# A change to a kernel

A Trainium2 kernel in raw Bass. Each change is traced through the code before it is run; then its result is given, and at the end why.

## The inputs

From the reference program:

~~~python
D_MODEL = 1024
BATCH = 1
SEQ = 256
DEPTH = 2
ATTN_HEADS = 8
HEAD_DIM = 64
ATTN_WIDTH = ATTN_HEADS * HEAD_DIM
POOL_WINDOWS = (2, 4, 8, 16)
POOL_GROUPS = len(POOL_WINDOWS)
POOL_GROUP_DIM = 64
POOL_WIDTH = POOL_GROUPS * POOL_GROUP_DIM
HGRN_HEADS = 4
HGRN_HEAD_DIM = 64
HGRN_WIDTH = HGRN_HEADS * HGRN_HEAD_DIM
MIX_WIDTH = ATTN_WIDTH + POOL_WIDTH + HGRN_WIDTH
SPLIT_SIZES = (ATTN_WIDTH, ATTN_WIDTH, ATTN_WIDTH, POOL_WIDTH, HGRN_WIDTH, HGRN_WIDTH, HGRN_WIDTH, HGRN_WIDTH)
IN_WIDTH = sum(SPLIT_SIZES)
D_FF = 2816
MOBA_BLOCK = 256
MOBA_TOPK = 3
MOBA_Q_CHUNK = 64
HGRN_CHUNK = 64
ROPE_THETA = 10000.0
EPS = 1e-6
NEG_INF = -1e30
LB_FLOOR = 1e-20
kernel_name = 'hybrid_moba_pool_hgrn2_macaron'
_drawn_inputs = setup_inputs
def setup_inputs(seed: int = 0) -> dict:
    key = jax.random.key(seed)
    ks = jax.random.split(key, 18)
    f32 = jnp.float32
    def normal(k, shape, scale):
        return jax.random.normal(k, shape, f32) * scale
    def gain(k, shape):
        return 1.0 + 0.05 * jax.random.normal(k, shape, f32)
    return {
        'x': normal(ks[0], (BATCH, SEQ, D_MODEL), 1.0),
        'ffn1_norm': gain(ks[1], (DEPTH, D_MODEL)),
        'ffn1_w_gate': normal(ks[2], (DEPTH, D_MODEL, D_FF), D_MODEL ** -0.5),
        'ffn1_w_up': normal(ks[3], (DEPTH, D_MODEL, D_FF), D_MODEL ** -0.5),
        'ffn1_w_down': normal(ks[4], (DEPTH, D_FF, D_MODEL), D_FF ** -0.5),
        'mix_norm': gain(ks[5], (DEPTH, D_MODEL)),
        'w_in': normal(ks[6], (DEPTH, D_MODEL, IN_WIDTH), D_MODEL ** -0.5),
        'q_norm': gain(ks[7], (DEPTH, HEAD_DIM)),
        'k_norm': gain(ks[8], (DEPTH, HEAD_DIM)),
        'pool_w': normal(ks[9], (DEPTH, POOL_GROUPS, POOL_GROUP_DIM, POOL_GROUP_DIM), POOL_GROUP_DIM ** -0.5),
        'pool_scale': gain(ks[10], (DEPTH, POOL_WIDTH)),
        'hgrn_lb': normal(ks[11], (DEPTH, HGRN_WIDTH), 0.5),
        'hgrn_out_norm': gain(ks[12], (DEPTH, HGRN_HEAD_DIM)),
        'w_out': normal(ks[13], (DEPTH, MIX_WIDTH, D_MODEL), MIX_WIDTH ** -0.5),
        'ffn2_norm': gain(ks[14], (DEPTH, D_MODEL)),
        'ffn2_w_gate': normal(ks[15], (DEPTH, D_MODEL, D_FF), D_MODEL ** -0.5),
        'ffn2_w_up': normal(ks[16], (DEPTH, D_MODEL, D_FF), D_MODEL ** -0.5),
        'ffn2_w_down': normal(ks[17], (DEPTH, D_FF, D_MODEL), D_FF ** -0.5),
    }
def setup_inputs(seed=0):
    import zlib
    import numpy as np
    out = dict(_drawn_inputs(seed))
    spreads = {}
    factors = {'q_norm': 7.207, 'k_norm': 7.035, 'hgrn_lb': 2.684, 'hgrn_out_norm': 3.417}
    for name, (base, spread) in spreads.items():
        noise = np.random.default_rng([zlib.crc32(name.encode()), seed]).standard_normal(out[name].shape)
        drawn = base * np.exp(spread * noise) if base else spread * noise
        out[name] = jnp.asarray(drawn.astype(out[name].dtype))
    for name, factor in factors.items():
        out[name] = (out[name] * factor).astype(out[name].dtype)
    return out
~~~

## The kernel

This version passes the check below. Parts that the changes do not touch are left out, as marked.

~~~python
from contextlib import ExitStack
import numpy as np
import concourse.bass as bass
from concourse import mybir
from concourse.alu_op_type import AluOpType as ALU
F32 = mybir.dt.float32
F32R = mybir.dt.float32r
BF16 = mybir.dt.bfloat16
I32 = mybir.dt.int32
U16 = mybir.dt.uint16
ACT = mybir.ActivationFunctionType
AX = mybir.AxisListType.X
P = 128
SEQ, D, DEPTH, FF = 256, 1024, 2, 2816
TILES = SEQ // P
KT = D // P
FT = FF // P
HEADS, HD = 8, 64
ATTN = HEADS * HD
POOL_WINDOWS = (2, 4, 8, 16)
POOL, HGRN, HH = 256, 256, 4
IN_WIDTH = 3 * ATTN + POOL + 4 * HGRN
EPS = 1e-6
NEG = -1e30
# ... lines 25 to 41 left out
QF, IG, QA, KA, VA, UP = range(6)
IN_COLS = [(3 * ATTN + POOL, 512), (3 * ATTN + POOL + 512, 512), (0, 512), (512, 512), (1024, 512), (3 * ATTN, POOL)]
LEVELS = [0, 32, 16, 8, 4, 2, 1, 64, 128]
PACKED = 7
LN_SHIFT = 40
BAND0 = P + 16
GU = 0
TR = 2
DN = 4
class Signal:
    def __init__(self, sem, per_layer, start=0):
        self.sem, self.per, self.start = sem, per_layer, start
    def at(self, l, n):
        return l * self.per + (self.start + n)
# ... lines 56 to 62 left out
def bc(ap, axis, shape):
    return ap.unsqueeze(axis).to_broadcast(shape)
def build(nc, a, out):
    ctx = ExitStack()
    with ctx:
        base = (nc.sbuf_base + 31) // 32 * 32
        cursor = [base]
        def place(name, shape, dt=F32, at=None):
            size = int(np.prod(shape[1:])) * {F32: 4, F32R: 4, BF16: 2, I32: 4}[dt]
            if at is None:
                at = cursor[0]
                cursor[0] += (size + 31) // 32 * 32
            return nc.alloc_sbuf_tensor_at(name, shape, dt, offset=at), at
        raw, _ = place("raw", [P, RAW, UNIT])
        whi, _ = place("whi", [P, 2, BLOCK], F32R)
        wlo, _ = place("wlo", [P, 2, BLOCK], F32R)
        x, _ = place("x", [P, TILES, D])
        xn, xn_at = place("xn", [P, TILES, D])
        hT_hi, _ = place("hT_hi", [P, KT, SEQ], F32R)
# ... lines 82 to 93 stand in the diff
        lbf, _ = place("lbf", [P, DEPTH, 2])
        oml, _ = place("oml", [P, DEPTH, 2])
        lbin, _ = place("lbin", [P, 2, DEPTH, 2])
        lbe, _ = place("lbe", [P, 8])
        halfneg, _ = place("halfneg", [P, 8])
        ss, _ = place("ss", [P, TILES, 2])
        var, _ = place("var", [P, TILES])
        rstd, _ = place("rstd", [P, TILES])
        hss, _ = place("hss", [P, 5, 8])
        hvar, _ = place("hvar", [P, 5, 8])
        hrs, _ = place("hrs", [P, 5, 8])
        scl, _ = place("scl", [P, TILES, 8])
        mx, _ = place("mx", [P, TILES, 8])
        nb, _ = place("nb", [P, TILES, 8])
        rows, _ = place("rows", [P, TILES, 8])
        rinv, _ = place("rinv", [P, TILES, 8])
        arena = cursor[0]
        act_hi, _ = place("act_hi", [P, FT, SEQ], F32R)
        act_lo, _ = place("act_lo", [P, FT, SEQ], F32R)
        ffn_end = cursor[0]
        cursor[0] = arena
        fsig, fsig_at = place("fsig", [P, 2 * SEQ])
        small, _ = place("small", [P, 2 * SEQ])
        key, _ = place("key", [P, 2 * SEQ])
        qry, _ = place("qry", [P, 2 * SEQ])
        pc, _ = place("pc", [P, 2 * SEQ])
        dec, _ = place("dec", [P, 2, 2 * SEQ])
        kl, _ = place("kl", [P, 2, 2 * SEQ])
        ql, _ = place("ql", [P, 2, 2 * SEQ])
        sp, _ = place("sp", [P, 8, 64])
        st, _ = place("st", [P, 8, P])
        s128, _ = place("s128", [P, 4, P])
        ig, _ = place("ig", [P, TILES, 512])
        qk, qk_at = place("qk", [P, 2, TILES, 512])
        rtmp, rtmp_at = place("rtmp", [P, 512])
        vv, _ = place("vv", [P, TILES, 512])
        qkT, _ = place("qkT", [P, 2, 4, SEQ])
        pT, _ = place("pT", [P, 2, 512])
        cursor[0] = max(cursor[0], ffn_end)
        assert cursor[0] <= nc.sbuf_usable_end, cursor[0] - nc.sbuf_usable_end
        qf, _ = place("qf", [P, TILES, 512], at=qk_at)
        p0, _ = place("p0", [P, 8, P], at=fsig_at)
        p1, _ = place("p1", [P, 8, SEQ], at=qk_at)
        dT, _ = place("dT", [P, 2, SEQ], at=rtmp_at)
        gs, _ = place("gs", [P, 2 * SEQ], at=xn_at)
        osq, _ = place("osq", [P, 2 * SEQ], at=xn_at + 2048)
        ya, _ = place("ya", [P, TILES, 512], at=xn_at + 4096)
        un, _ = place("un", [P, TILES, POOL], at=xn_at + 4096)
        ps = ctx.enter_context(nc.psum_tensor("ps", [P, 8, 512], F32))
        def signal(name, per, start=0):
            return Signal(ctx.enter_context(nc.semaphore(name)), per, start)
        consts_in = signal("consts_in", 0)
        lb_in = signal("lb_in", 0)
        x_in = [signal(f"x_in{t}", 0) for t in range(TILES)]
        ident_in = signal("ident_in", 0)
        gain_in = signal("gain_in", 3 * 16)
# ... lines 150 to 156 stand in the diff
        hi_ready = signal("hi_ready", UNITS)
        lo_ready = signal("lo_ready", UNITS, RAW)
        unit_used = signal("unit_used", UNITS, 4)
# ... lines 160 to 175 left out
        proj_out = signal("proj_out", 12)
# ... lines 177 to 182 left out
        pc_ready = signal("pc_ready", 1)
# ... lines 184 to 195 left out
        rope_ready = signal("rope_ready", 4)
        qkT_done = signal("qkT_done", 4)
        qkT_out_a = signal("qkT_out_a", 2)
# ... lines 199 to 205 stand in the diff
        yp_hi = signal("yp_hi", 1)
        yp_lo = signal("yp_lo", 1)
        ho_done = signal("ho_done", 1)
        yh_ready = signal("yh_ready", 1)
        yhT_done = signal("yhT_done", 1)
        yh_hi = signal("yh_hi", 1)
        yh_lo = signal("yh_lo", 1)
        pT_done = signal("pT_done", 3)
        pT_a = signal("pT_a", 3)
        pT_v = signal("pT_v", 3)
        pv_done = signal("pv_done", 3)
# ... lines 217 to 224 left out
        def tok(t):
            return slice(t * P, (t + 1) * P)
        def half(n):
            return slice(n * 512, (n + 1) * 512)
# ... lines 229 to 232 left out
        def load_unit(sp_, l, block, h, src, cols, pair=0):
            u = 2 * block + h
            s = u % RAW
            sp_.wait_ge(lo_ready.sem, l * UNITS + pair * 4 + (u + 1))
            plain_wait(sp_)
            for dst, view in src(raw[:, s, 0:cols]):
                sp_.dma_start(dst, view).then_inc(raw_in[s].sem, 16)
        def split_hi(act, l, block, h, cols=UNIT, pair=0):
# ... lines 241 to 245 left out
            act.activation(whi[:, slot(block), at:at + cols], raw[:, s, 0:cols], ACT.Copy).then_inc(hi_ready.sem, 1)
        def split_lo(dve, l, block, h, cols=UNIT, pair=0):
# ... lines 248 to 251 left out
            dve.tensor_tensor(wlo[:, w, at:at + cols], raw[:, u % RAW, 0:cols],
                              whi[:, w, at:at + cols].bitcast(F32), ALU.subtract).then_inc(lo_ready.sem, 1)
# ... lines 254 to 297 left out
        def norm_rows(dve, chain, l, n, t):
            dve.wait_ge(sq_ready.sem, sq_ready.at(l, 2 * n + t + 1))
            chain.step(dve.tensor_scalar(var[:, t:t + 1], ss[:, t, 0:1], ss[:, t, 1:2], 1.0 / D, ALU.add, ALU.mult))
            dve.tensor_scalar(var[:, t:t + 1], var[:, t:t + 1], EPS, None, ALU.add).then_inc(var_ready.sem, 1)
# ... lines 302 to 304 left out
            dve.scalar_tensor_tensor(xn[:, t, :], x[:, t, :], rstd[:, t:t + 1], gain[:, :], ALU.mult,
                                     ALU.mult).then_inc(xn_ready.sem, 1)
# ... lines 307 to 318 left out
        def bank_view(bank, lo=0, n=512, inner=P):
            return ps[:, bank, lo:lo + n].rearrange("p (j t) -> p j t", t=inner)
        def norm_hi(act, l, n, t, bank):
            for g in range(2):
                act.wait_ge(xT_done.sem, xT_done.at(l, 4 * n + 2 * t + g + 1))
                act.activation(hT_hi[:, 4 * g:4 * g + 4, tok(t)], bank_view(bank + g), ACT.Copy).then_inc(hhi_ready.sem, 1)
        def norm_lo(dve, l, n, t, bank):
            for g in range(2):
                dve.wait_ge(hhi_ready.sem, hhi_ready.at(l, 4 * n + 2 * t + g + 1))
                dve.tensor_tensor(hT_lo[:, 4 * g:4 * g + 4, tok(t)], bank_view(bank + g),
                                  hT_hi[:, 4 * g:4 * g + 4, tok(t)].bitcast(F32), ALU.subtract).then_inc(hlo_ready.sem, 1)
        def add_residual(dve, l, stage_no, t, banks, factor):
# ... lines 331 to 335 left out
            for hf in range(2):
                dve.scalar_tensor_tensor(x[:, t, half(hf)], ps[:, banks[t][hf], :], factor, x[:, t, half(hf)], ALU.mult,
                                         ALU.add).then_inc(resid.sem, 1)
# ... lines 339 to 371 left out
        def chunk_hi(act, l, f, c, t, pair=0):
# ... lines 373 to 375 left out
            act.activation(act_hi[:, bass.ds(first, 2), tok(t)], bank_view(TR + t, 0, CHUNK),
                           ACT.Copy).then_inc(ahi_ready.sem, 1)
        def chunk_product(dve, l, f, c, t, pair=0):
            n = idx(f, c, t)
            dve.wait_ge(gate_ready.sem, l * 4 * CHUNKS + pair * 4 + (n + 1))
            dve.tensor_tensor(xn[:, t, 0:CHUNK], xn[:, t, CHUNK:2 * CHUNK], ps[:, GU + t, CHUNK:2 * CHUNK],
                              ALU.mult).then_inc(prod_ready.sem, 1)
        def chunk_lo(dve, l, f, c, t, pair=0):
# ... lines 384 to 386 left out
            dve.tensor_tensor(act_lo[:, bass.ds(first, 2), tok(t)], bank_view(TR + t, 0, CHUNK),
                              act_hi[:, bass.ds(first, 2), tok(t)].bitcast(F32), ALU.subtract).then_inc(alo_ready.sem, 1)
# ... lines 389 to 470 left out
        def proj_products(pe, l, part, t, between=None):
            block = B_IN + part
            width = IN_COLS[part][1]
            if part >= 3:
                pe.wait_ge(proj_out.sem, proj_out.at(l, 2 * (part - 3) + t + 1))
# ... lines 476 to 492 left out
        def proj_wait(eng, l, part, t):
            if t == 0:
                eng.wait_ge(proj_done.sem, proj_done.at(l, part + 1))
            else:
                eng.wait_ge(unit_used.sem, unit_used.at(l, 2 * (B_IN + part) + 2))
        def head_rows(h):
            return slice(64 * (h % 2), 64 * (h % 2) + 64)
        def level_products(pe, l, v):
# ... lines 501 to 504 left out
            if v == PACKED + 1:
                pe.wait_ge(proj_out.sem, proj_out.at(l, 2 * KA + 2))
            plain_wait(pe)
            for h in range(HH):
                r, hh, bank = head_rows(h), h // 2, (TR if v <= PACKED else 0) + h % 2
                ks = (key if b == 0 else kl[:, v % 2, :])[r, hh * SEQ:(hh + 1) * SEQ]
                qs = (qry if b == 0 else ql[:, v % 2, :])[r, hh * SEQ:(hh + 1) * SEQ]
                if b <= 32:
                    for c in range(4):
                        at = (2 * hh + c // 2) * 64
                        mm = pe.matmul(ps[64 * (c % 2):64 * (c % 2) + 64, bank, at:at + 64], ks[:, c * 64:c * 64 + 64],
                                       qs[:, c * 64:c * 64 + 64], start=True, stop=True)
                elif b == 64:
                    for t in range(TILES):
                        at = (2 * hh + t) * 64
                        mm = pe.matmul(ps[0:64, bank, at:at + 64], ks[:, t * P:t * P + 64], qs[:, t * P + 64:(t + 1) * P],
                                       start=True, stop=True)
                else:
                    mm = pe.matmul(ps[:, bank, hh * P:(hh + 1) * P], ks[:, 0:P], qs[:, P:SEQ], start=True, stop=True)
            mm.then_inc(lev_done.sem, 1)
        def s_bank(t, h):
# ... lines 526 to 528 left out
            return (6 if hh < 2 else 2) + par, (hh % 2) * SEQ
        def mix_tensor(pe, l):
            pe.wait_ge(consts_in.sem, 16 * N_CONSTS)
# ... lines 532 to 534 left out
            def qf_transpose():
                pe.wait_ge(proj_out.sem, proj_out.at(l, 2))
                for which in (1, 0):
                    for ft in range(2):
                        for t in range(TILES):
                            mm = pe.transpose(ps[:, TR + which, ft * SEQ + t * P:ft * SEQ + (t + 1) * P],
# ... lines 541 to 544 left out
            for part in (QA, KA, VA, UP):
                for t in range(TILES):
                    proj_products(pe, l, part, t)
                    level_products(pe, l, 2 * (part - QA) + t)
            level_products(pe, l, 8)
            for w in range(2):
                for t in range(TILES):
                    bank = (2, 3, 0, 1)[2 * w + t]
                    pe.wait_ge(rope_ready.sem, rope_ready.at(l, 2 * w + t + 1))
                    if t == 0:
                        pe.wait_ge(lev_out_a.sem, lev_out_a.at(l, w + 1))
# ... lines 556 to 571 stand in the diff
            pe.wait_ge(st_ready.sem, st_ready.at(l, 2))
            for t in range(TILES):
                for h in range(HH):
                    o = ps[:, 1, t * 256 + h * 64:t * 256 + (h + 1) * 64]
                    mm = pe.matmul(o, st[:, 4 * (h % 2) + 2 * (h // 2) + t, :], ig[:, t, h * 64:(h + 1) * 64], start=True,
                                   stop=t == 0)
                    if t == 1:
# ... lines 579 to 613 stand in the diff
            probs_transpose(pe, l, 2)
            y_transpose(pe, l, 0)
            probs_values(pe, l, 2)
            pe.wait_ge(ya_lo.sem, ya_lo.at(l, 1))
            out_products(pe, l, 1, 0, (0,))
            y_transpose(pe, l, 1)
            out_products(pe, l, 1, 0, (1,)).then_inc(dn_done.sem, 1)
            pe.wait_ge(ya_lo.sem, ya_lo.at(l, 2))
            out_products(pe, l, 1, 1, between=lambda: norm_transpose(pe, l, 2, 0, 4))
# ... lines 623 to 626 left out
        def probs_transpose(pe, l, n):
            if n > 0:
                pe.wait_ge(pT_a.sem, pT_a.at(l, n))
                pe.wait_ge(pT_v.sem, pT_v.at(l, n))
            for j in range(8):
                h, kt = batch(n, j)
                src = p0[:, h, :] if n == 0 else p1[:, h, kt * P:(kt + 1) * P]
                mm = pe.transpose(ps[:, 4 + j // 4, (j % 4) * P:(j % 4 + 1) * P], src, ident[:, :])
            mm.then_inc(pT_done.sem, 1)
        def probs_values(pe, l, n):
            pe.wait_ge(pT_a.sem, pT_a.at(l, n + 1))
            pe.wait_ge(pT_v.sem, pT_v.at(l, n + 1))
            for h in (range(8) if n == 0 else range(4 * (n - 1), 4 * n)):
                tiles = 1 if n == 0 else 2
                for kt in range(tiles):
                    j = h if n == 0 else h - 4 * (n - 1) + 4 * kt
                    mm = pe.matmul(ps[:, min(n, 1), h * HD:(h + 1) * HD], pT[:, j // 4, (j % 4) * P:(j % 4 + 1) * P],
                                   vv[:, kt, h * HD:(h + 1) * HD], start=kt == 0, stop=kt == tiles - 1)
            mm.then_inc(pv_done.sem, 1)
# ... lines 646 to 650 left out
        def out_products(pe, l, j, t, halves=(0, 1), between=None):
            block = B_OUT + j
            for h in halves:
                if t == 0:
                    unit_ready(pe, l, block, h)
                for k in range(2):
                    if between and (h, k) == (1, 1):
                        between()
                    at = 2 * h + k
                    kt = at + (4 if j == 0 else 0)
                    mm = products(pe, [ps[:, DN_MIX[t][n], :] for n in range(2)], hT_hi[:, kt, tok(t)],
                                  hT_lo[:, kt, tok(t)], slot(block), [at * D, at * D + 512], j == 0 and at == 0,
                                  j == 1 and at == 3)
                if t == 1:
                    mm.then_inc(unit_used.sem, 1)
            return mm
# ... lines 667 to 669 left out
        def proj_copy(act, l, part, t, dst):
            proj_wait(act, l, part, t)
            act.activation(dst, ps[:, PROJ[part][t], 0:IN_COLS[part][1]], ACT.Copy).then_inc(proj_out.sem, 1)
# ... lines 673 to 677 left out
        def mix_scalar(act, l):
# ... lines 679 to 684 left out
            act.activation(fsig[:, :], ps[:, TR + 1, :], ACT.Sigmoid).then_inc(sig_ready.sem, 1)
# ... lines 686 to 688 left out
            act.wait_ge(proj_out.sem, proj_out.at(l, 4))
# ... lines 690 to 692 left out
            act.activation(fsig[:, :], fsig[:, :], ACT.Ln).then_inc(ln_ready.sem, 1)
# ... lines 694 to 696 left out
            for part in (QA, KA, VA, UP):
                for t in range(TILES):
                    v = 2 * (part - QA) + t
                    if part in (QA, KA):
                        proj_wait(act, l, part, t)
# ... lines 702 to 704 left out
                        act.activation(osq[:, :], ps[:, PROJ[part][t], :], ACT.Square).then_inc(hsq_ready.sem, 1)
                        proj_copy(act, l, part, t, qk[:, part - QA, t, :])
                    elif part == VA:
                        proj_copy(act, l, part, t, vv[:, t, :])
                    else:
                        proj_copy(act, l, part, t, un[:, t, :])
                    if v + 2 <= PACKED + 1:
                        level_decay(act, l, v + 2)
                    if part < UP:
                        split_hi(act, l, B_IN + part + 2, t, unit_cols(B_IN + part + 2))
            act.wait_ge(clear_done.sem, clear_done.at(l, 1))
            act.wait_ge(lev_done.sem, lev_done.at(l, 8))
            act.activation(st[0:64, :, 64:P].rearrange("p (b n) t -> p b n t", b=2),
                           ps[0:64, TR:TR + 2, 0:256].rearrange("p b (n t) -> p b n t", t=64),
                           ACT.Copy).then_inc(lev_out_a.sem, 1)
            act.wait_ge(lev_done.sem, lev_done.at(l, 9))
            act.activation(s128[:, :, :].rearrange("p (b n) t -> p b (n t)", b=2), ps[:, 0:2, 0:256],
                           ACT.Copy).then_inc(lev_out_a.sem, 1)
            for w in range(2):
                act.wait_ge(qkT_done.sem, qkT_done.at(l, 2 * w + 1))
                act.activation(qkT[:, w, :, tok(0)], bank_view((2, 0)[w]), ACT.Copy).then_inc(qkT_out_a.sem, 1)
            def softmax_exp(t, heads):
                for h in heads:
                    bank, at = s_bank(t, h)
                    keys = (t + 1) * P
# ... lines 730 to 756 stand in the diff
            probs_out(1)
            probs_out(2)
            for t in range(TILES):
                act.wait_ge(yaT_done.sem, yaT_done.at(l, t + 1))
                act.activation(hT_hi[:, 0:4, tok(t)], bank_view(t), ACT.Copy).then_inc(ya_hi.sem, 1)
        def mix_vector(dve, chain, l):
            dve.wait_ge(consts_in.sem, 16 * N_CONSTS)
# ... lines 764 to 766 left out
            for ft in range(2):
                cols = slice(ft * SEQ, (ft + 1) * SEQ)
                ins = dve.tensor_scalar(fsig[:, cols], fsig[:, cols], oml_now[:, ft:ft + 1], lbf_now[:, ft:ft + 1],
                                        ALU.mult, ALU.add)
            chain.step(ins)
            chain.step(dve.tensor_scalar(small[:, :], fsig[:, :], 2.0 ** -32, None, ALU.is_lt))
            chain.step(dve.tensor_scalar(dec[:, 0, :], small[:, :], 2.0 ** LN_SHIFT - 1.0, 1.0, ALU.mult, ALU.add))
            dve.tensor_tensor(fsig[:, :], fsig[:, :], dec[:, 0, :], ALU.mult).then_inc(f_ready.sem, 1)
            dve.wait_ge(sig_ready.sem, sig_ready.at(l, 2))
            for ft in range(2):
                cols = slice(ft * SEQ, (ft + 1) * SEQ)
                dve.tensor_scalar(key[:, cols], key[:, cols], oml_now[:, ft:ft + 1], None, ALU.mult)
            dve.scalar_tensor_tensor(qry[:, :], ps[:, TR, :], HD ** -0.5, qry[:, :], ALU.mult,
                                     ALU.mult).then_inc(kq_ready.sem, 1)
# ... lines 781 to 787 stand in the diff
                dve.wait_ge(lev_done.sem, lev_done.at(l, v + 1))
                plain_wait(dve)
                for par in range(2):
                    ins = dve.copy_predicated(sp[:, 4 * par:4 * par + 4, :], bc(levmask[:, v, :], 1, [P, 4, 64]),
                                              bank_view(TR + par, 0, 256, 64))
                ins.then_inc(lev_out.sem, 1)
            def level_factors(v):
                b = LEVELS[v]
                dve.wait_ge(dec_ready.sem, dec_ready.at(l, v))
                if v >= 3:
                    dve.wait_ge(lev_done.sem, lev_done.at(l, v - 1))
                fl, fr = level_halves(dec[:, v % 2, :], b)
                dve.scalar_tensor_tensor(level_halves(kl[:, v % 2, :], b)[0], fl, 1.0, level_halves(key[:, :], b)[0],
                                         ALU.min, ALU.mult)
                dve.scalar_tensor_tensor(level_halves(ql[:, v % 2, :], b)[1], fr, 1.0, level_halves(qry[:, :], b)[1],
                                         ALU.min, ALU.mult).then_inc(kq_ready.sem, 1)
            def head_squares(n):
                nh = 8
                dve.wait_ge(hsq_ready.sem, hsq_ready.at(l, n + 1))
                dve.tensor_reduce(hss[:, n, 0:nh], osq[:, :].rearrange("p (h d) -> p h d", d=HD), AX,
                                  ALU.add).then_inc(hsum_done.sem, 1)
# ... lines 809 to 822 stand in the diff
                dve.wait_ge(qkT_done.sem, qkT_done.at(l, 2 * w + 2))
                dve.tensor_copy(qkT[:, w, :, tok(1)], bank_view((3, 1)[w])).then_inc(qkT_out_v.sem, 1)
            for t in range(TILES):
                dve.wait_ge(hrs_ready.sem, hrs_ready.at(l, t + 1))
                dve.tensor_scalar(scl[:, t, :], hrs[:, t, :], HD ** -0.5, None, ALU.mult)
            def softmax_bias(n):
                t, heads = (0, slice(0, 8)) if n == 0 else (1, slice(4 * n - 4, 4 * n))
                dve.wait_ge(s_done.sem, s_done.at(l, n + 1))
                keys = (t + 1) * P
                for par in range(2):
                    first = heads.start + par
                    dve_in = bank_view(s_bank(t, first)[0], 0, 512, keys)
                    ins = dve.tensor_reduce(mx[:, t, first:heads.stop:2], dve_in, AX, ALU.max)
                chain.step(ins)
                dve.scalar_tensor_tensor(nb[:, t, heads], mx[:, t, heads], -1.0, scl[:, t, heads], ALU.mult,
# ... lines 838 to 868 stand in the diff
                                  bc(rinv[:, t, :], 2, [P, 8, HD]), ALU.mult).then_inc(ya_ready.sem, 1)
            def attention_lo(t):
                dve.wait_ge(ya_hi.sem, ya_hi.at(l, t + 1))
                dve.tensor_tensor(hT_lo[:, 0:4, tok(t)], bank_view(t), hT_hi[:, 0:4, tok(t)].bitcast(F32),
                                  ALU.subtract).then_inc(ya_lo.sem, 1)
            attention_rows(0)
            split_block(split_lo, dve, l, B_OUT + 1)
            probs_out(1)
            probs_out(2)
# ... lines 878 to 880 left out
        def mix_pool(pool, chain, l):
# ... lines 882 to 890 left out
            chain.step(pool.tensor_tensor(g3, g3, ig[:, :, 256:512], ALU.mult))
            gh = gs[:, :].rearrange("p (h d) -> p h d", d=HD)
            pool.tensor_tensor(gh, gh, rgain[:, bass.ds(l, 1), 4, :].to_broadcast([P, 8, HD]), ALU.mult).then_inc(gate_done.sem, 1)
            pool.wait_ge(pc_ready.sem, pc_ready.at(l, 1))
            def level_difference(v):
# ... lines 896 to 898 left out
                src = pc[:, :].rearrange("p (n j) -> p n j", j=2 * b)
                dst = dec[:, v % 2, :].rearrange("p (n j) -> p n j", j=2 * b)
                if b < P:
                    ref = src[:, :, b - 1:b].to_broadcast([P, 2 * SEQ // (2 * b), 2 * b])
                    pool.tensor_tensor(dst, src, ref, ALU.subtract).then_inc(dif_ready.sem, 1)
                else:
                    ref = src[:, :, b - 1:b].to_broadcast([P, 2, b])
                    pool.tensor_tensor(dst[:, :, 0:b], src[:, :, 0:b], ref, ALU.subtract)
                    pool.tensor_copy(dst[:, :, b:2 * b], src[:, :, b:2 * b]).then_inc(dif_ready.sem, 1)
# ... lines 908 to 910 left out
            def rotate(w, t):
                part = QA + w
                head_rstd(2 * w + t)
                pool.wait_ge(proj_out.sem, proj_out.at(l, 2 * part + t + 1))
# ... lines 915 to 924 left out
                pool.tensor_tensor(z, z, tmp, ALU.add).then_inc(rope_ready.sem, 1)
# ... lines 926 to 938 left out
            pool.wait_ge(lev_out.sem, lev_out.at(l, PACKED))
            pool.wait_ge(dif_ready.sem, dif_ready.at(l, 8))
            for c in range(2):
# ... lines 942 to 944 left out
                r = slice(64 * c, 64 * c + 64)
# ... lines 946 to 948 left out
        oml_now, _ = place("oml_now", [P, 2], at=None)
        lbf_now, _ = place("lbf_now", [P, 2])
        pscale_now, _ = place("pscale_now", [P, 2])
        rope_now, _ = place("rope_now", [P, TILES, 4, HD])
        pool_now, _ = place("pool_now", [P, 2, P])
        assert cursor[0] <= nc.sbuf_usable_end, cursor[0] - nc.sbuf_usable_end
        layer_ready = signal("layer_ready", 4)
        poolw_in = signal("poolw_in", 4 * 16)
        def layer_tables(pool, l):
            pool.wait_ge(consts_in.sem, 16 * N_CONSTS)
# ... lines 959 to 961 left out
            for dst, src in ((oml_now, oml), (lbf_now, lbf), (pscale_now, lbin[:, 1])):
                pool.tensor_copy(dst[:, :], src[:, bass.ds(l, 1), :].rearrange("p o c -> p (o c)")).then_inc(
                    layer_ready.sem, 1)
            for k in range(4):
                for t in range(TILES):
                    ins = pool.tensor_tensor(rope_now[:, t, k, :], trig[:, t, k % 2, :],
                                             rgain[:, bass.ds(l, 1), k, :].rearrange("p o d -> p (o d)"), ALU.mult)
            ins.then_inc(layer_ready.sem, 1)
            pool.wait_ge(layer_ready.sem, layer_ready.at(l, 4))
            for g in range(4):
                r = slice(64 * (g % 2), 64 * (g % 2) + 64)
                pool.dma_start(pool_now[r, g // 2, r],
                               a["pool_w"][bass.ds(l, 1), g].rearrange("o c e -> (o c) e")).then_inc(poolw_in.sem, 16)
# ... lines 975 to 980 stand in the diff
                    sp_.dma_start(ident[:, :], a["c_ident"]).then_inc(ident_in.sem, 16)
            def load_gain(l, n, name):
                if n > 0:
                    sp_.wait_ge(xn_ready.sem, xn_ready.at(l, 2 * n))
                plain_wait(sp_)
                src = a[name][bass.ds(l, 1), :]
                sp_.dma_start(gain[:, :], src.to_broadcast([P, D])).then_inc(gain_in.sem, 16)
            def gate_up(l, f, c, h, pair=0):
                wg, wu = (("ffn1_w_gate", "ffn1_w_up"), ("ffn2_w_gate", "ffn2_w_up"))[f]
                def src(dst):
                    d = dst.rearrange("p (k g c) -> p k g c", k=4, g=2)
# ... lines 992 to 995 left out
            def rows_of(l, name, first, per, width, col=0):
                def src(dst):
                    d = dst.rearrange("p (k c) -> p k c", k=per)
# ... lines 999 to 1006 left out
            def load_ffn(l, f):
                b0, bd = (B_FFN1, B_FFN2)[f], (B_DOWN1, B_DOWN2)[f]
                for h in range(2):
                    load_unit(sp_, l, b0, h, gate_up(l, f, 0, h), UNIT)
                with chunk_pairs(sp_) as i:
                    for e in range(2):
                        for h in range(2):
                            load_unit(sp_, l, b0 + 1 + e, h, gate_up(l, f, 1 + e, h, i), UNIT, i)
# ... lines 1015 to 1017 left out
                for j in range(DOWN):
                    cols = unit_cols(bd + j)
                    per = cols // D
                    for h in range(2):
                        load_unit(sp_, l, bd + j, h, rows_of(l, name, (4 * j + h * per) * P, per, D), cols)
            with sp_.Fori(0, DEPTH) as l:
                sp_.wait_ge(xn_ready.sem, xn_ready.at(l, 0))
                load_gain(l, 0, "ffn1_norm")
                load_ffn(l, 0)
                for part, (col, width) in enumerate(IN_COLS):
                    for h in range(2):
                        load_unit(sp_, l, B_IN + part, h, rows_of(l, "w_in", h * 512, 4, width, col), 4 * width)
                load_gain(l, 2, "ffn2_norm")
                for j in range(2):
                    for h in range(2):
                        load_unit(sp_, l, B_OUT + j, h, rows_of(l, "w_out", (512 if j == 0 else 0) + h * 256, 2, D), UNIT)
                load_ffn(l, 1)
            for t in range(TILES):
                sp_.wait_ge(resid.sem, 12 + (DEPTH - 1) * 12 + 8 + 2 * t + 2)
                sp_.dma_start(out[0, tok(t), :], x[:, t, :]).then_inc(out_done.sem, 16)
            sp_.wait_ge(out_done.sem, 32)
        @block.gpsimd
# ... lines 1040 to 1054 stand in the diff
            with pool.Fori(0, DEPTH) as l:
                chain = Chain(pchain, pool, l)
                for n in range(3):
                    for t in range(TILES):
# ... lines 1059 to 1080 left out
        @block.vector
        def _(dve):
            dve.sem_inc(lo_ready.sem, RAW)
            dve.sem_inc(prod_ready.sem, 2)
# ... lines 1085 to 1090 stand in the diff
                ins.then_inc(setup_v.sem, 1)
                dve.wait_ge(setup_v.sem, vsteps[0])
            link(dve.tensor_tensor(lbe[:, 4:6], lbin[:, 0, 0, :], lbin[:, 0, 1, :], ALU.max))
            dve.tensor_tensor(lbe[:, 0:2], lbin[:, 0, 0, :], lbe[:, 4:6], ALU.subtract)
            link(dve.tensor_tensor(lbe[:, 2:4], lbin[:, 0, 1, :], lbe[:, 4:6], ALU.subtract))
            dve.sem_inc(lb_exp.sem, 1)
            dve.wait_ge(lb_exp.sem, 2)
            link(dve.tensor_tensor(lbe[:, 4:6], lbe[:, 0:2], lbe[:, 2:4], ALU.add))
            link(dve.reciprocal(lbe[:, 6:8], lbe[:, 4:6]))
            link(dve.tensor_tensor(lbt[:, 1, :], lbe[:, 0:2], lbe[:, 6:8], ALU.mult))
            link(dve.tensor_scalar(lbf[:, :, :], lbt[:, :, :], LB_FLOOR, None, ALU.max))
            link(dve.tensor_scalar(oml[:, :, :], lbt[:, :, :], -1.0, 1.0, ALU.mult, ALU.add))
# ... lines 1103 to 1121 left out
        def _(pe):
            pe.sem_inc(unit_used.sem, 4)
            pe.wait_ge(ident_in.sem, 16)
            with pe.Fori(0, DEPTH) as l:
                norm_transpose(pe, l, 0, 0, TR)
                ffn_tensor(pe, l, 0)
                mix_tensor(pe, l)
# ... lines 1129 to 1136 stand in the diff
    tok = np.arange(SEQ)
    inv = THETA ** (-np.arange(HD // 2, dtype=np.float32) / np.float32(HD // 2))
    ang = (tok.astype(np.float32)[:, None] * inv[None, :].astype(np.float32)).astype(np.float32)
    cos, sin = np.cos(ang), np.sin(ang)
    trig = np.stack([np.concatenate([cos, cos], 1), np.concatenate([-sin, sin], 1)], 1)
    trig = trig.reshape(TILES, P, 2, HD).transpose(1, 0, 2, 3).astype(np.float32)
    s, t = np.arange(64)[:, None], np.arange(64)[None, :]
    levels = []
    for b in LEVELS[:PACKED]:
# ... lines 1146 to 1150 left out
    levels = np.tile(np.stack(levels, 1).astype(np.int32), (2, 1, 1))
    band = np.zeros((len(POOL_WINDOWS), SEQ, SEQ), np.float64)
    for g, w in enumerate(POOL_WINDOWS):
        for q in range(SEQ):
            lo = max(0, q + 1 - w)
            band[g, lo:q + 1, q] = 1.0 / min(q + 1, w)
            band[g, q, q] -= 1.0
    keep = (np.arange(2 * SEQ) % P != 0)
# ... lines 1159 to 1171 stand in the diff
    swapped = [np.concatenate([g[:, HD // 2:], g[:, :HD // 2]], 1) for g in (q, k)]
    gains = np.stack([q, swapped[0], k, swapped[1], o], 1)[None]
    rows = np.stack([arrays.pop(name) for name in ("hgrn_lb", "pool_scale")])
    rows = rows.reshape(2, DEPTH, 2, P).transpose(3, 0, 1, 2)
    return {"head_gains": np.ascontiguousarray(gains), "feature_rows": np.ascontiguousarray(rows)}
def kernel(**inputs):
# ... lines 1178 to 1180 left out
    arrays = {name: np.ascontiguousarray(v) for name, v in inputs.items()}
    arrays.update(constants())
    arrays.update(small_operands(arrays))
    args = {name: nc.dram_tensor(name, v.shape, mybir.dt.from_np(v.dtype), kind="ExternalInput").ap()
            for name, v in arrays.items()}
    out = nc.dram_tensor("out", (1, SEQ, D), F32, kind="ExternalOutput").ap()
    build(nc, args, out)
    return run_bass_kernel_spmd(nc, [arrays], core_ids=[0]).results[0]["out"]
~~~

## The check

Each version is built for the chip and then run in the instruction-level simulator with its race detector on. The run must end, and the outputs must be finite and agree with the reference within bounds. A version can fail by a data race, a semaphore race, a deadlock, NaN or inf, wrong values, a read of memory that it has not written, or a refusal by the build. The simulator fills memory that was never written with NaN and refuses most reads of bytes that still belong to an earlier tile.

## Change 1, to the kernel above

~~~diff
--- before.py
+++ after.py
@@ -82,12 +82,11 @@
         hT_lo, _ = place("hT_lo", [P, KT, SEQ], F32R)
         gain, _ = place("gain", [P, D])
         ident, _ = place("ident", [P, P])
-        ident16, _ = place("ident16", [P, P], BF16)
-        causal16, _ = place("causal16", [P, P], BF16)
+        bits, _ = place("bits", [P, 2 * P + 2 * SEQ], BF16)
+        ident16, causal16, scan_keep = bits[:, 0:P], bits[:, P:2 * P], bits[:, 2 * P:]
         levmask, _ = place("levmask", [P, PACKED, 64], I32)
-        scan_keep, _ = place("scan_keep", [P, 2 * SEQ], BF16)
-        band0, _ = place("band0", [P, 4, BAND0])
-        band1, _ = place("band1", [P, 4, P])
+        bands, _ = place("bands", [P, 4, BAND0 + P])
+        band0, band1 = bands[:, :, 0:BAND0], bands[:, :, BAND0:]
         trig, _ = place("trig", [P, TILES, 2, HD])
         rgain, _ = place("rgain", [P, DEPTH, 5, HD])
         lbt, _ = place("lbt", [P, DEPTH, 2])
@@ -150,7 +149,7 @@
         raw_in = [signal(f"raw_in{i}", UNITS // RAW * 32) for i in range(RAW)]
         out_done = signal("out_done", 0)
         passed = signal("passed", 0)
-        poolw_zero = signal("poolw_zero", 0)
+        tables_clear = signal("tables_clear", 0)
         lb_exp = signal("lb_exp", 0)
         setup_v = signal("setup_v", 0)
         ready_v = signal("ready_v", 0)
@@ -199,7 +198,7 @@
         qkT_out_v = signal("qkT_out_v", 2)
         s_done = signal("s_done", 3)
         nb_ready = signal("nb_ready", 3)
-        exp_done = signal("exp_done", 3)
+        exp_done = signal("exp_done", 4)
         dT_done = signal("dT_done", 1)
         dT_out = signal("dT_out", 1)
         yp_done = signal("yp_done", 1)
@@ -556,16 +555,24 @@
                     for j in range(4):
                         mm = pe.transpose(ps[:, bank, j * P:(j + 1) * P], qk[:, w, t, j * P:(j + 1) * P], ident[:, :])
                     mm.then_inc(qkT_done.sem, 1)
+            pe.wait_ge(proj_out.sem, proj_out.at(l, 12))
+            for g in range(4):
+                rows_ = slice(64 * (g % 2), 64 * (g % 2) + 64)
+                at = (g // 2) * SEQ
+                pe.matmul(ps[rows_, 6, at:at + BAND0], un[:, 0, g * 64:(g + 1) * 64], band0[:, g, :], start=g < 2,
+                          stop=False, skip_group_check=True)
+                mm = pe.matmul(ps[rows_, 6, at + P:at + SEQ], un[:, 1, g * 64:(g + 1) * 64], band1[:, g, :], start=False,
+                               stop=True, skip_group_check=True)
+            mm.then_inc(dT_done.sem, 1)
             pe.wait_ge(qkT_out_a.sem, qkT_out_a.at(l, 2))
             pe.wait_ge(qkT_out_v.sem, qkT_out_v.at(l, 2))
-            pe.wait_ge(proj_out.sem, proj_out.at(l, 12))
             def scores(t, heads):
                 keys = (t + 1) * P
                 for h in heads:
                     bank, at = s_bank(t, h)
                     pe.matmul(ps[:, bank, at:at + keys], qkT[head_rows(h), 0, h // 2, tok(t)],
                               qkT[head_rows(h), 1, h // 2, 0:keys], start=True, stop=True)
-                    mm = pe.matmul(ps[:, bank, at + t * P:at + keys], ident16[:, :], causal16[:, :], start=False, stop=True,
+                    mm = pe.matmul(ps[:, bank, at + t * P:at + keys], ident16, causal16, start=False, stop=True,
                                    skip_group_check=True)
                 mm.then_inc(s_done.sem, 1)
             scores(0, range(HEADS))
@@ -579,35 +586,28 @@
                         mm = pe.matmul(o, s128[:, 2 * (h % 2) + h // 2, :], ig[:, 0, h * 64:(h + 1) * 64], start=False,
                                        stop=True)
             mm.then_inc(ho_done.sem, 1)
-            for g in range(4):
-                rows_ = slice(64 * (g % 2), 64 * (g % 2) + 64)
-                at = (g // 2) * SEQ
-                pe.matmul(ps[rows_, 0, at:at + BAND0], un[:, 0, g * 64:(g + 1) * 64], band0[:, g, :], start=g < 2,
-                          stop=False, skip_group_check=True)
-                mm = pe.matmul(ps[rows_, 0, at + P:at + SEQ], un[:, 1, g * 64:(g + 1) * 64], band1[:, g, :], start=False,
-                               stop=True, skip_group_check=True)
-            mm.then_inc(dT_done.sem, 1)
+            pe.wait_ge(dT_out.sem, dT_out.at(l, 1))
             scores(1, range(0, 4))
+            scores(1, range(4, HEADS))
+            pe.wait_ge(poolw_in.sem, poolw_in.at(l, 4 * 16))
+            for g2 in range(2):
+                mm = pe.matmul(ps[:, 0, g2 * SEQ:(g2 + 1) * SEQ], pool_now[:, g2, :], dT[:, g2, :], start=True, stop=True)
+            mm.then_inc(yp_done.sem, 1)
+            pe.wait_ge(exp_done.sem, exp_done.at(l, 2))
+            probs_transpose(pe, l, 0)
             pe.wait_ge(yh_ready.sem, yh_ready.at(l, 1))
             for ft in range(2):
                 for t in range(TILES):
                     mm = pe.transpose(ps[:, 1, ft * SEQ + t * P:ft * SEQ + (t + 1) * P],
                                       osq[:, t * 256 + ft * P:t * 256 + (ft + 1) * P], ident[:, :])
             mm.then_inc(yhT_done.sem, 1)
-            pe.wait_ge(dT_out.sem, dT_out.at(l, 1))
-            pe.wait_ge(poolw_in.sem, poolw_in.at(l, 4 * 16))
-            for g2 in range(2):
-                mm = pe.matmul(ps[:, 0, g2 * SEQ:(g2 + 1) * SEQ], pool_now[:, g2, :], dT[:, g2, :], start=True, stop=True)
-            mm.then_inc(yp_done.sem, 1)
-            scores(1, range(4, HEADS))
-            pe.wait_ge(exp_done.sem, exp_done.at(l, 1))
-            probs_transpose(pe, l, 0)
             pe.wait_ge(yp_lo.sem, yp_lo.at(l, 1))
-            pe.wait_ge(yh_lo.sem, yh_lo.at(l, 1))
-            pe.wait_ge(exp_done.sem, exp_done.at(l, 2))
-            out_products(pe, l, 0, 0)
             probs_values(pe, l, 0)
             pe.wait_ge(exp_done.sem, exp_done.at(l, 3))
+            out_products(pe, l, 0, 0, (0,))
+            pe.wait_ge(yh_lo.sem, yh_lo.at(l, 1))
+            out_products(pe, l, 0, 0, (1,))
+            pe.wait_ge(exp_done.sem, exp_done.at(l, 4))
             probs_transpose(pe, l, 1)
             out_products(pe, l, 0, 1)
             probs_values(pe, l, 1)
@@ -730,27 +730,28 @@
                     ins = act.activation((p0, p1)[t][:, h, :], ps[:, bank, at:at + keys], ACT.Exp, bias=nb[:, t, h:h + 1],
                                          scale=scl[:, t, h:h + 1], accum_out=rows[:, t, h:h + 1])
                 ins.then_inc(exp_done.sem, 1)
+            act.wait_ge(dT_done.sem, dT_done.at(l, 1))
+            act.activation(dT[:, :, :].rearrange("p g t -> p (g t)"), ps[:, 6, :], ACT.Copy).then_inc(dT_out.sem, 1)
             act.wait_ge(nb_ready.sem, nb_ready.at(l, 1))
-            softmax_exp(0, range(8))
+            softmax_exp(0, range(0, 4))
             act.wait_ge(ho_done.sem, ho_done.at(l, 1))
             act.activation(osq[:, :], ps[:, 1, :], ACT.Square).then_inc(hsq_ready.sem, 1)
-            act.wait_ge(dT_done.sem, dT_done.at(l, 1))
-            act.activation(dT[:, :, :].rearrange("p g t -> p (g t)"), ps[:, 0, :], ACT.Copy).then_inc(dT_out.sem, 1)
-            act.wait_ge(yhT_done.sem, yhT_done.at(l, 1))
-            act.activation(hT_hi[:, 6:8, :].rearrange("p g t -> p (g t)"), ps[:, 1, :], ACT.Copy).then_inc(yh_hi.sem, 1)
+            softmax_exp(0, range(4, 8))
             act.wait_ge(nb_ready.sem, nb_ready.at(l, 2))
             softmax_exp(1, range(0, 4))
+            def probs_out(n):
+                act.wait_ge(pT_done.sem, pT_done.at(l, n + 1))
+                if n > 0:
+                    act.wait_ge(pv_done.sem, pv_done.at(l, n))
+                act.activation(pT[:, 0, :], ps[:, 4, :], ACT.Copy).then_inc(pT_a.sem, 1)
             act.wait_ge(yp_done.sem, yp_done.at(l, 1))
             for g in range(2):
                 ins = act.activation(hT_hi[:, 4 + g, :], ps[:, 0, g * SEQ:(g + 1) * SEQ], ACT.Copy,
                                      scale=pscale_now[:, g:g + 1])
             ins.then_inc(yp_hi.sem, 1)
-            def probs_out(n):
-                act.wait_ge(pT_done.sem, pT_done.at(l, n + 1))
-                if n > 0:
-                    act.wait_ge(pv_done.sem, pv_done.at(l, n))
-                act.activation(pT[:, 0, :], ps[:, 4, :], ACT.Copy).then_inc(pT_a.sem, 1)
             probs_out(0)
+            act.wait_ge(yhT_done.sem, yhT_done.at(l, 1))
+            act.activation(hT_hi[:, 6:8, :].rearrange("p g t -> p (g t)"), ps[:, 1, :], ACT.Copy).then_inc(yh_hi.sem, 1)
             act.wait_ge(nb_ready.sem, nb_ready.at(l, 3))
             softmax_exp(1, range(4, 8))
             split_block(split_hi, act, l, B_OUT + 1)
@@ -781,7 +782,7 @@
             dve.wait_ge(ln_ready.sem, ln_ready.at(l, 1))
             chain.step(dve.scalar_tensor_tensor(fsig[:, :], small[:, :], -LN_SHIFT * float(np.log(2.0)), fsig[:, :],
                                                 ALU.mult, ALU.add))
-            dve.tensor_tensor_scan(pc[:, :], scan_keep[:, :], fsig[:, :], 0.0, ALU.mult, ALU.add).then_inc(pc_ready.sem, 1)
+            dve.tensor_tensor_scan(pc[:, :], scan_keep, fsig[:, :], 0.0, ALU.mult, ALU.add).then_inc(pc_ready.sem, 1)
             split_block(split_lo, dve, l, B_IN + 3)
             dve.wait_ge(clear_done.sem, clear_done.at(l, 1))
             def level_take(v):
@@ -809,14 +810,15 @@
                 dve.wait_ge(hsum_done.sem, hsum_done.at(l, n + 1))
                 dve.tensor_scalar(hvar[:, n, 0:nh], hss[:, n, 0:nh], 1.0 / HD, EPS, ALU.mult,
                                   ALU.add).then_inc(hvar_ready.sem, 1)
+            level_factors(1)
             for part in (QA, KA, VA, UP):
                 for t in range(TILES):
                     v = 2 * (part - QA) + t
-                    if v > 0:
-                        level_take(v - 1)
-                    level_factors(v + 1)
                     if part in (QA, KA):
-                        head_squares(2 * (part - QA) + t)
+                        head_squares(v)
+                    if v < PACKED:
+                        level_take(v)
+                        level_factors(v + 2)
                     if part < UP:
                         split_lo(dve, l, B_IN + part + 2, t, unit_cols(B_IN + part + 2))
             for w in range(2):
@@ -838,31 +840,31 @@
                                          ALU.mult).then_inc(nb_ready.sem, 1)
             softmax_bias(0)
             head_squares(4)
+            softmax_bias(1)
             dve.wait_ge(hrs_ready.sem, hrs_ready.at(l, 5))
             dve.wait_ge(gate_done.sem, gate_done.at(l, 1))
             hv = "p (h d) -> p h d"
             chain.step(dve.tensor_tensor(osq[:, :].rearrange(hv, d=HD), ps[:, 1, :].rearrange(hv, d=HD),
                                          bc(hrs[:, 4, :], 2, [P, 8, HD]), ALU.mult))
             dve.tensor_tensor(osq[:, :], osq[:, :], gs[:, :], ALU.mult).then_inc(yh_ready.sem, 1)
-            softmax_bias(1)
-            dve.wait_ge(yh_hi.sem, yh_hi.at(l, 1))
-            dve.tensor_tensor(hT_lo[:, 6:8, :].rearrange("p g t -> p (g t)"), ps[:, 1, :],
-                              hT_hi[:, 6:8, :].rearrange("p g t -> p (g t)").bitcast(F32),
-                              ALU.subtract).then_inc(yh_lo.sem, 1)
+            def probs_out(n):
+                dve.wait_ge(pT_done.sem, pT_done.at(l, n + 1))
+                if n > 0:
+                    dve.wait_ge(pv_done.sem, pv_done.at(l, n))
+                dve.tensor_copy(pT[:, 1, :], ps[:, 5, :]).then_inc(pT_v.sem, 1)
             dve.wait_ge(yp_hi.sem, yp_hi.at(l, 1))
             for g in range(2):
                 ins = dve.scalar_tensor_tensor(hT_lo[:, 4 + g, :], ps[:, 0, g * SEQ:(g + 1) * SEQ], pscale_now[:, g:g + 1],
                                                hT_hi[:, 4 + g, :].bitcast(F32), ALU.mult, ALU.subtract)
             ins.then_inc(yp_lo.sem, 1)
+            probs_out(0)
+            dve.wait_ge(yh_hi.sem, yh_hi.at(l, 1))
+            dve.tensor_tensor(hT_lo[:, 6:8, :].rearrange("p g t -> p (g t)"), ps[:, 1, :],
+                              hT_hi[:, 6:8, :].rearrange("p g t -> p (g t)").bitcast(F32),
+                              ALU.subtract).then_inc(yh_lo.sem, 1)
             softmax_bias(2)
-            def probs_out(n):
-                dve.wait_ge(pT_done.sem, pT_done.at(l, n + 1))
-                if n > 0:
-                    dve.wait_ge(pv_done.sem, pv_done.at(l, n))
-                dve.tensor_copy(pT[:, 1, :], ps[:, 5, :]).then_inc(pT_v.sem, 1)
-            probs_out(0)
             def attention_rows(t):
-                dve.wait_ge(exp_done.sem, exp_done.at(l, 1 + 2 * t))
+                dve.wait_ge(exp_done.sem, exp_done.at(l, 2 + 2 * t))
                 chain.step(dve.reciprocal(rinv[:, t, :], rows[:, t, :]))
                 dve.wait_ge(pv_done.sem, pv_done.at(l, 1 + 2 * t))
                 dve.tensor_tensor(ya[:, t, :].rearrange(hv, d=HD), ps[:, t, :].rearrange(hv, d=HD),
@@ -975,6 +977,7 @@
         block = ctx.enter_context(nc.Block())
         @block.sync
         def _(sp_):
+            sp_.dma_start(lbin[:, :, :, :], a["feature_rows"]).then_inc(lb_in.sem, 16)
             for t in range(TILES):
                 sp_.dma_start(x[:, t, :], a["x"][0, tok(t), :]).then_inc(x_in[t].sem, 16)
                 if t == 0:
@@ -1040,15 +1043,13 @@
         def _(pool):
             pool.memset(halfneg[:, :], -0.5)
             pool.memset(pool_now[:, :, :], 0.0)
-            pool.memset(lbt[:, :, :], 0.0).then_inc(poolw_zero.sem, 1)
-            pool.wait_ge(poolw_zero.sem, 1)
-            pool.dma_start(lbin[:, :, :, :], a["feature_rows"]).then_inc(lb_in.sem, 16)
+            pool.memset(lbt[:, :, :], 0.0).then_inc(tables_clear.sem, 1)
+            pool.wait_ge(tables_clear.sem, 1)
             pool.dma_start(rgain[:, :, :, :], a["head_gains"].to_broadcast([P, DEPTH, 5, HD])).then_inc(consts_in.sem, 16)
-            for dst, name in ((trig, "c_trig"), (levmask, "c_levels"), (ident16, "c_ident16"), (causal16, "c_causal"),
-                              (scan_keep, "c_keep"), (band0, "c_band0"), (band1, "c_band1")):
-                idx_ = tuple(slice(None) for _ in a[name].shape)
-                dst = dst[idx_].bitcast(U16) if name in BITS16 else dst[idx_]
-                pool.dma_start(dst, a[name]).then_inc(consts_in.sem, 16)
+            pool.dma_start(trig[:, :, :, :], a["c_trig"]).then_inc(consts_in.sem, 16)
+            pool.dma_start(levmask[:, :, :], a["c_levels"]).then_inc(consts_in.sem, 16)
+            pool.dma_start(bits[:, :].bitcast(U16), a["c_bits"]).then_inc(consts_in.sem, 16)
+            pool.dma_start(bands[:, :, :], a["c_bands"]).then_inc(consts_in.sem, 16)
             for t in range(TILES):
                 pool.wait_ge(x_in[t].sem, 16)
                 pool.sem_inc(resid.sem, 8 + 2 if t == 0 else 2)
@@ -1085,6 +1086,7 @@
             dve.sem_inc(alo_ready.sem, 2)
             dve.sem_inc(xn_ready.sem, 6)
             dve.wait_ge(lb_in.sem, 16)
+            dve.wait_ge(tables_clear.sem, 1)
             vsteps = [0]
             def link(ins):
                 vsteps[0] += 1
@@ -1129,8 +1131,7 @@
                 ffn_tensor(pe, l, 1)
 V_STEPS = 16
 P_STEPS = 11
-BITS16 = ("c_ident16", "c_causal", "c_keep")
-N_CONSTS = 8
+N_CONSTS = 5
 def constants():
     def bits16(table):
         return (np.ascontiguousarray(table, dtype=np.float32).view(np.uint32) >> 16).astype(np.uint16)
@@ -1159,13 +1160,10 @@
     q, k = np.arange(P)[:, None], np.arange(P)[None, :]
     return {
         "c_ident": np.eye(P, dtype=np.float32),
-        "c_ident16": bits16(np.eye(P)),
-        "c_causal": bits16(np.where(k <= q, 0.0, NEG)),
+        "c_bits": bits16(np.concatenate([np.eye(P), np.where(k <= q, 0.0, NEG), np.broadcast_to(keep, (P, 2 * SEQ))], 1)),
         "c_trig": trig,
         "c_levels": levels,
-        "c_keep": bits16(np.broadcast_to(keep, (P, 2 * SEQ))),
-        "c_band0": np.ascontiguousarray(band[:, :P, :BAND0].transpose(1, 0, 2)).astype(np.float32),
-        "c_band1": np.ascontiguousarray(band[:, P:, P:].transpose(1, 0, 2)).astype(np.float32),
+        "c_bands": np.concatenate([band[:, :P, :BAND0], band[:, P:, P:]], 2).transpose(1, 0, 2).astype(np.float32, order="C"),
     }
 def small_operands(arrays):
     q, k, o = (arrays.pop(name) for name in ("q_norm", "k_norm", "hgrn_out_norm"))
~~~

### Trace

1. The hunks in diff order.
   - Tables: `ident16`, `causal16`, `scan_keep` become slices of `bits`; `band0`, `band1` become slices of `bands`.
   - `poolw_zero` becomes `tables_clear`; `exp_done` goes from 3 to 4 per layer.
   - PE: the band products move from bank 0 to bank 6 and ahead of `scores(0)`. `scores`, yp, transposes and `out_products` are reordered.
   - ACT: the `dT` copy comes first, tile-0 exp is split in two, and the yp/yh copies are reordered.
   - DVE: the level loop is re-rolled, `softmax_bias(1)` moves earlier, and yp_lo, `probs_out(0)`, yh_lo are reordered.
   - SP issues the `lbin` load; the Pool issues five constant loads; DVE gains a `tables_clear` wait; `N_CONSTS` is 5; host tables are concatenated.

2. Tables. `bits` is 2·128+512 = 768 bf16 = 1536 bytes, equal to 256+256+1024. `bands` is 4·272·4 = 4352 bytes, equal to 4·144·4 + 4·128·4. There is no growth. Host: `c_bits` is [128, 768] in the order eye, causal, keep, which matches 0:128, 128:256, 256:768. `c_bands` is (4,128,144) joined with (4,128,128) on axis 2, transposed to (128,4,272). Matmul operands such as `band1[:, g, :]` keep unit inner step and partitions in dim 0. Legal.

3. Constant counts. Loads on `consts_in`: rgain, trig, levmask, bits, bands = 5, so 80 = `16 * N_CONSTS`. All five must be complete for 80, and `lb_in` is separate, as before.

4. Does moving `lbin` to SP lose an order? Previously the load was issued after the Pool's wait on `poolw_zero` for the memset of `lbt`, so `lb_in` implied the memset. Now SP does not wait, but DVE has `dve.wait_ge(tables_clear.sem, 1)` before `lbt[:, 1, :]` is written. That closes the WAW. `layer_tables` copies `lbin[:, 1]`, `oml` and `lbf`; its further waits are in lines 959 to 961, left out. It never took its order from `consts_in` counting lbin, and `oml` itself depends on DVE after `lb_in`.

5. Band products in bank 6. Who last read bank 6? The wait `proj_out.at(l, 12)` covers every projection copy by ACT. g=0 (partitions 0:64, columns 0:144) and g=1 (64:128) use start. The Trainium skill's PSUM page says a start clears the bank's bits on the written quadrants, so g=2 and g=3 at columns 256:400 find clear bits and overwrite. band1 at 128:256 adds on 128:144 and overwrites 144:256. All 512 columns are written before ACT reads `ps[:, 6, :]`.

6. `dT` shares bytes with `rtmp` (2048 each) and is now written earlier. Could the Pool's rotation still read `rtmp`? `dT_done` follows the qkT transposes, whose last wait is `rope_ready.at(l, 4)`, and that increment sits on `pool.tensor_tensor(z, z, tmp, ALU.add)`, the last reader shown. Lines 926 to 938 are left out, and nothing printed shows another use. `un` is complete at 12 and `ya`, on the same bytes, is written only after `pv_done`.

7. Bank 6 reuse. `scores(1, range(0, 4))` has heads 0 to 3 in banks 6 and 7. It follows `pe.wait_ge(dT_out.sem, ...)`, whose increment is on the ACT copy. Scores for 4 to 7 go to 2 and 3, whose qkT readers were waited for through `qkT_out_a` and `qkT_out_v`. The yp products enter bank 0, last read by ACT's qkT copy (w=1), also behind `qkT_out_a` 2.

8. `exp_done` numbers: tile 0 heads 0–3 gives 1, 4–7 gives 2, tile 1 heads 0–3 gives 3, 4–7 gives 4. `probs_transpose(0)` waits for 2 and reads all of p0. `out_products(0, 0)` waits for 3, formerly 2: the same event. `probs_transpose(1)` waits for 4, formerly 3. `attention_rows` uses 2+2t = 2 and 4. Layer 1 runs 5 to 8 with `per` 4. Every printed user was renumbered.

9. `out_products(..., (0,))` uses kt 4 and 5, the pool half, after `yp_lo`. Half `(1,)` uses 6 and 7 after `yh_lo`. Start only at at=0, so the two calls form one accumulation. The intervening waits write nothing to its banks.

10. Banks 0 and 1. `probs_values(0)` writes bank 0 after `yp_lo`, the later of the two readers (`yp_hi` precedes it). The yh transposes write bank 1 after `yh_ready`; the ACT Square and DVE's product both precede that through `hsq_ready` and the chain. `probs_values(1)` writes bank 1 after `yh_lo`. In `probs_transpose(0)`, banks 4/5 must be free of tile-0 scores. The `t == 0` return of `s_bank` is left out, but since PE formerly wrote 0, 1, 6, 7, 2, 3 before exp was waited for, tile 0 fits only 4/5, and exp 2 frees them.

11. Is there a cycle? PE: scores1a, scores1b, yp, exp 2, pT0, yh_ready, yhT, yp_lo, pv0, exp 3, out(0), yh_lo, out(1), exp 4. ACT: dT, exp0a, Square, exp0b, nb 2, exp1a, yp_hi, pT_a, yh_hi, nb 3, exp1b. DVE: bias0, squares(4), bias1, yh, yp_lo, pT_v, yh_lo, bias2. bias1 needs s_done 2, needing `dT_out`, first on ACT. yh_ready needs only Square, bias1, the Pool. pT_a needs pT0, which needs exp0b. yh_hi needs yhT, which needs yh. exp1b needs bias2, which needs s_done 3, already passed by PE. All edges point forward.

12. Level loop. Call factors f, take k, squares q, split p. Old: f(1) q0 p0 k0 f(2) q1 p1 k1 f(3)... New: f(1) q0 k0 f(2) p0 q1 k1 f(3) p1... Middle, v=3: q3, k3, f(5), p3. Last: v=6 gives k6, f(8), and v=7 gives nothing. The totals stay f 1..8, k 0..6. Only p(v) slid behind k(v) and f(v+2).

13. Do k(v) or f(v+2) need p(v)? k(v) needs `lev_done` v+1, from PE after projection v, whose block was split two parts earlier. f(v+2) needs `dec_ready` v+2; ACT does `level_decay(act, l, v + 2)` before its own `split_hi` of step v. The ACT split of v−1 before it can need a staging slot freed only by earlier lo splits, already issued by DVE. No cycle. `kl` slot v%2 is overwritten by f(v+2) after `lev_done` v+1, when level v has been multiplied.

14. Chain counts on DVE: no `chain.step` is added or removed, so `V_STEPS` 16 holds. `nb` for tile 1 lies beside what ACT reads for tile 0, in other elements. `pT` on layer 1 is rewritten after `pT_done`, behind the previous layer's `probs_values` on PE.

15. Weighing. The riskiest new access is the bank 6 band product with its early copy to `dT`. It is closed by `proj_out` 12, `rope_ready` 4 and the added `dT_out` wait before `scores(1, ...)`. The `lbt` order is closed by the DVE wait on `tables_clear`. What stays open rests on lines left out only. The forecast is that the version passes.

Verdict before the run: it passes the check (chance of passing: 88 in 100).

### Result

The version passed the check.

## Why change 1 passed

A near version failed with a data race:

~~~text
RaceCondition: Single-core race (core 0)
WRITE(lbt_63) without proper synchronization with prior op WRITE(lbt_63) which is Pool instruction #7, but this WRITE is only synchronized with Pool instructions through #4.
Prior Instruction I-752 :  PL Memset out=[dt.float32@lbt_63_set:[[4, 128], [1, 4]]] mode=Const constant=0  update:S[poolw_zero]++1
Current Instruction I-1844 : DVE TensorTensor wait:S[setup_v]>=4 out=[dt.float32@lbt_63_set+2:[[4, 128], [1, 2]]] in=[dt.float32@lbe_67_set:[[8, 128], [1, 2]], dt.float32@lbe_67_set+6:[[8, 128], [1, 2]]] op=AluOpType.mult  update:S[setup_v]++1
~~~

From that version to this one:

~~~diff
--- before.py
+++ after.py
@@ -150,5 +150,5 @@
         out_done = signal("out_done", 0)
         passed = signal("passed", 0)
-        poolw_zero = signal("poolw_zero", 0)
+        tables_clear = signal("tables_clear", 0)
         lb_exp = signal("lb_exp", 0)
         setup_v = signal("setup_v", 0)
@@ -1044,6 +1044,6 @@
             pool.memset(halfneg[:, :], -0.5)
             pool.memset(pool_now[:, :, :], 0.0)
-            pool.memset(lbt[:, :, :], 0.0).then_inc(poolw_zero.sem, 1)
-            pool.wait_ge(poolw_zero.sem, 1)
+            pool.memset(lbt[:, :, :], 0.0).then_inc(tables_clear.sem, 1)
+            pool.wait_ge(tables_clear.sem, 1)
             pool.dma_start(rgain[:, :, :, :], a["head_gains"].to_broadcast([P, DEPTH, 5, HD])).then_inc(consts_in.sem, 16)
             pool.dma_start(trig[:, :, :, :], a["c_trig"]).then_inc(consts_in.sem, 16)
@@ -1087,4 +1087,5 @@
             dve.sem_inc(xn_ready.sem, 6)
             dve.wait_ge(lb_in.sem, 16)
+            dve.wait_ge(tables_clear.sem, 1)
             vsteps = [0]
             def link(ins):
~~~

The place that could most easily break is `lbt`. Before the change the Pool cleared it, waited on `poolw_zero`, and only then issued the `lbin` load. DVE's `dve.wait_ge(lb_in.sem, 16)` therefore also implied that the clear was finished. The load now starts on SP with no wait, so `lb_in` says nothing about the Pool.

The near version had only that wait. Its message names the pair: Pool Memset I-752 over `[[4, 128], [1, 4]]`, and DVE TensorTensor I-1844 at offset +2. The latter is the write of `lbt[:, 1, :]` from `lbe[:, 0:2]` and `lbe[:, 6:8]`. DVE was ordered behind the Pool only through #4, while the memset is #7. The `setup_v` wait counts DVE's own steps and cannot cover it.

The passing version adds `dve.wait_ge(tables_clear.sem, 1)`, whose increment sits on that memset. It precedes both the write and the later reads of all of `lbt` for `lbf` and `oml`. The rename by itself orders nothing.

The deciding rule is in the message: two writes of the same bytes on different engines need a semaphore order. The Trainium skill's architecture page agrees that engines synchronise only through semaphores. What the race would do on a chip is not run.

The trace in hindsight. The forecast was right. Step 4 decided it: it asked which order moving `lbin` removes and closed the write pair with the `tables_clear` wait, exactly the near version's fault. Step 15 ranked the bank 6 products as riskier, but it kept the `lbt` line among its reasons. Step 5 rests on left-out lines for who used bank 6 before, step 10 infers tile 0's banks 4 and 5 from a left-out return, and step 13 leans on the left-out body of `split_hi`. The pass settles for the simulator that these bank reuses are ordered and that the moved `split_lo` makes no cycle; it says nothing about the chip.

To carry over. When a DMA load moves from one engine's queue to another, list what its completion semaphore used to imply about earlier work on the old queue, and check that each consumer of that work is still ordered behind it, by a wait on it or through a chain of other waits.
